# A change to a kernel

A Trainium2 kernel in raw Bass. Each change is traced through the code before it is run; then its result is given, and at the end why.

## The inputs

From the reference program:

~~~python
D_MODEL = 1024
BATCH = 1
SEQ = 256
DEPTH = 2
GRID_W = 64
CTX_LEN = 256
D_FF = ((8 * D_MODEL // 3 + 255) // 256) * 256
HALF_STEP = 0.5
N_MOD = 9
RMS_EPS = 1e-6
NEG_INF = -1e30
CONV_CH = D_MODEL // 4
CONV_K = 3
POOL_CH = D_MODEL // 4
POOL_WINDOWS = (2, 4, 8, 16)
POOL_GROUP = POOL_CH // 4
NA_HEAD_DIM = 64
NA_CH = D_MODEL // 2
NA_HEADS = NA_CH // NA_HEAD_DIM
NA_KH_MAX = 8
NA_KW = 16
NA_QC = 16
NA_KB = NA_QC + NA_KW - 1
D_MIX = CONV_CH + POOL_CH + NA_CH
OFF_B = CONV_CH
OFF_C = 2 * CONV_CH
OFF_P = 3 * CONV_CH
OFF_Q = 3 * CONV_CH + POOL_CH
OFF_K = OFF_Q + NA_CH
OFF_V = OFF_K + NA_CH
D_IN = OFF_V + NA_CH
HEAD_DIM = 64
SWA_Q_HEADS = 8
SWA_KV_HEADS = 2
SWA_WINDOW = 128
SB_HEADS = 8
SB_Q_BLOCK = 128
MOBA_HEADS = 8
MOBA_BLOCK = 256
MOBA_TOPK = 3
MOBA_Q_CHUNK = 16
BRANCH_WIDTH = 512
N_BRANCHES = 3
D_FF_2 = 2816
CONV_WIDTH = 3
ROPE_THETA = 10000.0
D_IN_2 = sum(IN_SIZES)
_drawn_inputs = setup_inputs
def setup_inputs(seed=0):
    out = dict(first_inputs(seed))
    for name, value in second_inputs(seed + 1).items():
        if name != "x":
            out[name + "_2"] = value
    return out
def setup_inputs(seed=0):
    import zlib
    import numpy as np
    out = dict(_drawn_inputs(seed))
    spreads = {}
    factors = {'b_mod': 2.696,
     'norm_g': 3.592,
     'rpb': 8.0,
     'norm_mix_2': 3.762,
     'sinks_2': 7.261,
     'norm_ffn_2': 2.798,
     'conv_b_2': 5.707,
     'norm_final_2': 2.822}
    for name, (base, spread) in spreads.items():
        noise = np.random.default_rng([zlib.crc32(name.encode()), seed]).standard_normal(out[name].shape)
        drawn = base * np.exp(spread * noise) if base else spread * noise
        out[name] = __import__('jax').numpy.asarray(drawn.astype(out[name].dtype))
    for name, factor in factors.items():
        out[name] = (out[name] * factor).astype(out[name].dtype)
    return out
~~~

## The kernel

This version passes the check below. Parts that the changes do not touch are left out, as marked.

~~~python
import concourse.bass as bass
from concourse import mybir
from contextlib import ExitStack
import numpy as np
F32 = mybir.dt.float32
F32R = mybir.dt.float32r
ALU = mybir.AluOpType
ACT = mybir.ActivationFunctionType
AX = mybir.AxisListType
P = 128
D = 1024
KD = D // P
S = 256
# ... lines 14 to 25 left out
Y_HI = (0, 1, 16, 17, 8, 9, 10, 11)
Y_LO = (2, 3, 18, 19, 12, 13, 14, 15)
Y_ORDER = (4, 5, 6, 0, 1, 2, 3, 7)
Y_JOINT = 3
SLOTS = 4
# ... lines 31 to 37 left out
def constant_table():
    parts = {}
    row = np.arange(P)
    parts["ident"] = np.eye(P)
# ... lines 42 to 47 left out
    parts["rot"] = rot
    parts["tri"] = (row[:, None] >= row[None, :]).astype(float)
    inv = (np.float32(10000.0) ** (-np.arange(0, HD, 2, dtype=np.float32) / np.float32(HD))).astype(np.float32)
    ang = np.arange(S, dtype=np.float32)[None, :] * inv[row % (HD // 2)][:, None]
    parts["cos"] = np.cos(ang.astype(np.float32))
    parts["sin"] = np.sin(ang.astype(np.float32))
    causal = np.where(row[None, :] <= row[:, None], 0.0, NEG)
    parts["m_causal"] = np.concatenate([causal, np.zeros((P, P)), causal], 1)
    parts["m_band"] = np.concatenate([causal, np.where(row[None, :] > row[:, None], 0.0, NEG), causal], 1)
    past = np.where(row[:, None] < row[None, :], 0.0, NEG)
    parts["m_past"] = np.concatenate([past, np.zeros((P, P)), past], 1)
# ... lines 59 to 61 left out
    parts["m_near"] = np.where(ok, 3.0e38, NEG)[:, ::-1]
# ... lines 63 to 67 left out
    parts["inv_count"] = cnt.reshape(P, 2 * S)
    at, cols = 0, {}
    for name, a in parts.items():
        cols[name] = (at, at + a.shape[1])
        at += a.shape[1]
    return np.concatenate([a.astype(np.float32) for a in parts.values()], 1), cols
CONSTS, CONST_COLS = constant_table()
FIRST_COLS = CONST_COLS["ident"][1]
class Phase:
    def __init__(self, kind, n, k, width, source, start, **more):
        self.kind, self.n, self.k, self.width, self.source, self.start = kind, n, k, width, source, start
        self.more = more
        self.quads = more.get("quads") is not None
        self.lead = more.get("quads") or 0
        self.stride = 4
def build_program(nc, x, c, ctx, c_ctx, w_mod, b_mod, norm_g, ffn_w_in, ffn_w_out, w_in, conv_w, pool_w,
                  pool_scale, rpb, w_out, final_g, norm_mix_2, w_in_2, b_gate_2, sinks_2, w_branch_2,
                  w_out_2, norm_ffn_2, w_up_2, conv_w_2, conv_b_2, w_down_2, norm_final_2, consts, out):
    K = 1024
    base = 17 * K
    region = {}
    at = base
    for name, size in (("x", 16 * K), ("h", 32 * K), ("g", 40 * K), ("raw", 16 * K), ("hi", 16 * K), ("lo", 16 * K),
                       ("mod", 16 * K), ("bias", 12 * K), ("vt", 9 * K + 256), ("scr", 16 * K)):
        region[name] = at
        at += size
    top = [at]
    def fixed(name, shape, dt, offset):
        return nc.alloc_sbuf_tensor_at(name, shape, dt, offset=offset)
    def small(name, shape, dt=F32):
        t = fixed(name, shape, dt, top[0])
        top[0] += (int(np.prod(shape[1:])) * 4 + 31) // 32 * 32
        return t
    X = fixed("X", [P, KD, 512], F32, region["x"])
    H_hi = fixed("H_hi", [P, KD, 512], F32R, region["h"])
# ... lines 103 to 108 stand in the diff
    pool_a = fixed("pool_a", [P, 2, 280], F32, region["mod"] + 6 * K)
    pool_b = fixed("pool_b", [P, 2, 280], F32, region["mod"] + 6 * K + 2240)
    pool_c = fixed("pool_c", [P, 2, 2, S], F32, region["mod"] + 6 * K + 4480)
    tokens_in = fixed("tokens_in", [P, 4, D], F32, region["g"])
    rows_in = fixed("rows_in", [P, 6, P], F32, region["g"] + 16 * K)
    bias_t = fixed("bias_t", [P, 8, 6, 64], F32, region["bias"])
    c_pad = fixed("c_pad", [P, KD, 32], F32, region["mod"])
    mod_rows = fixed("mod_rows", [P, QUAD], F32, region["mod"] + 4 * K)
    quad_acc = fixed("quad_acc", [P, 2, QUAD], F32, region["mod"] + 4 * K)
    quad_ring = [fixed("quad_ring0", [P, 4, QUAD], F32, region["vt"]), fixed("quad_ring1", [P, 4, QUAD], F32, region["mod"] + 8 * K)]
    quad_first = [fixed("quad_first0", [P, KD, QUAD], F32, region["h"]), fixed("quad_first1", [P, KD, QUAD], F32, region["h"] + 16 * K),
                  fixed("quad_first2", [P, KD, QUAD], F32, region["g"] + 24 * K)]
    X2 = fixed("X2", [P, KD, S], F32, region["x"] + 24 * K)
    gates = fixed("gates", [P, N_GATE, S], F32, region["x"])
    H2_hi = fixed("H2_hi", [P, KD, S], F32R, region["x"] + 32 * K)
    H2_lo = fixed("H2_lo", [P, KD, S], F32R, region["x"] + 40 * K)
    U2 = fixed("U2", [P, N_QKV, S], F32, region["g"])
    merged = fixed("merged", [P, KD, S], F32, region["g"] + 30 * K)
    T2 = fixed("T2", [P, KD, S], F32, region["g"] + 30 * K)
    T_half = [fixed("T_half0", [P, KD, S], F32, region["g"] + 32 * K), fixed("T_half1", [P, KD, S], F32, region["g"] + 8 * K)]
    XG_hi = fixed("XG_hi", [P, KD, S], F32R, region["mod"])
    XG_lo = fixed("XG_lo", [P, KD, S], F32R, region["mod"] + 8 * K)
# ... lines 131 to 136 stand in the diff
    raw = fixed("raw", [P, SLOTS, 1024], F32, region["raw"])
    w_hi = fixed("w_hi", [P, SLOTS, 1024], F32R, region["hi"])
    w_lo = fixed("w_lo", [P, SLOTS, 1024], F32R, region["lo"])
    vt = fixed("vt", [P, 9 * S], F32, region["vt"])
    probs = fixed("probs", [P, 2, 2, 512], F32, region["scr"])
    probs_t = fixed("probs_t", [P, 2, 2, 512], F32, region["scr"] + 8 * K)
    sil = fixed("sil", [P, 2, 512], F32, region["scr"])
    g32 = fixed("g32", [P, 2, 512], F32, region["scr"] + 4 * K)
    sq = fixed("sq", [P, 2, 512], F32, region["scr"] + 8 * K)
    sq_sum = fixed("sq_sum", [P, 512], F32, region["scr"] + 12 * K)
    rstd_diag = fixed("rstd_diag", [P, 4, P], F32, region["scr"] + 14 * K)
    sb_z = fixed("sb_z", [P, 4, 2, 384], F32, region["scr"])
    sb_e = [fixed(f"sb_e{j}", [P, 2, 384], F32, region["scr"] + 12 * K if j == 3 else region["g"] + (30 + 3 * j) * K)
            for j in range(4)]
    k_swap = fixed("k_swap", [P, S], F32, region["bias"] + 8 * K)
    rope_t = fixed("rope_t", [P, 2, S], F32, region["bias"] + 9 * K)
# ... lines 153 to 159 left out
    modv = small("modv", [P, 6, 3, KD, 2])
# ... lines 161 to 209 left out
    bank = [psum[:, b, :] for b in range(8)]
# ... lines 211 to 214 left out
    def sem(name):
        return nc.alloc_semaphore(name)
# ... lines 217 to 232 left out
    quad_pe = sem("quad_pe")
    quad_step = sem("quad_step")
    quad_rows = sem("quad_rows")
    quad_turned = sem("quad_turned")
    quad_folded = sem("quad_folded")
    quad_moved = sem("quad_moved")
# ... lines 239 to 244 stand in the diff
    conv1_done = sem("conv1_done")
    g_mul_done = sem("g_mul_done")
    conv0_done = sem("conv0_done")
    sq_done = sem("sq_done")
    sq_added = sem("sq_added")
    stat_done = sem("stat_done")
# ... lines 251 to 306 left out
    final_t = sem("final_t")
    final_copy = sem("final_copy")
    final_copy_act = sem("final_copy_act")
    s_store = sem("s_store")
    plan = []
    units = [0]
# ... lines 313 to 318 stand in the diff
        ph.g0 = hidden[0]
        ph.gm0 = hidden[0] - GLU_TILES
        ph.h0 = splits[0] - KD
        if kind == "branch":
            ph.merge0 = 8 * ph.more["layer"]
            ph.h0 = splits[0]
# ... lines 325 to 330 stand in the diff
            ph.quad0 = quads[0] - ph.lead
            quads[0] += n // 4 - ph.lead
        units[0] += n
        if plan and plan[-1][0] == "norm" and plan[-1][1]["kind"] in ("plain", "double"):
            ph.more["raw_first"] = nm = plan[-1][1]
            nm["next"] = ph
        if plan and plan[-1][0] == "norm" and plan[-1][1].get("halves"):
            ph.more["halved"] = nm = plan[-1][1]
            nm["next"] = ph
        moving = more.get("moving", "h")
        follows_norm = bool(plan) and plan[-1][0] == "norm"
        ph.after_store = kind == "store" and bool(plan) and plan[-1][0] == "gemm" and plan[-1][1].kind == "store"
        if moving == "merged" or kind == "store" and follows_norm:
            ph.joint = 3
        elif moving == "g" and k == THIRDS[2] and more["seg"] is None:
            ph.joint = 3
        elif moving == "g" or kind in ("glu", "conv_glu") and follows_norm:
# ... lines 348 to 355 left out
    sets = dict(sq=0, add=0, set=0, root=0, half=0)
    raws = [0]
    rs_count = [0]
    def norm(kind, **more):
        nm = dict(kind=kind, r=n_norm[0], h0=splits[0], a0=affines[0], x0=raws[0], rs0=rs_count[0],
                  sq0=sets["sq"], add0=sets["add"], set0=sets["set"], root0=sets["root"], half0=sets["half"], **more)
        norms.append(nm)
        halves = more.get("halves", False)
        sets["sq"] += 12 if halves else 0 if kind == "first" else KD
        sets["add"] += 9 if halves else 0 if kind == "first" else KD - 2
        sets["set"] += 2 if halves else 1
        sets["root"] += 2 if halves or kind == "double" else 1
        if halves:
# ... lines 369 to 372 left out
            nm["tile"] = T_half[1 if before.more["moving"] == "y" else 0]
# ... lines 374 to 408 left out
    def ffn(width, w1, w2, seg, stats, conv_layer=None, quads_at={}, then_read={}):
        for third, tiles in enumerate(THIRDS):
            gemm("glu" if conv_layer is None else "conv_glu", 2 * tiles, KD, width,
                 pair_source(w1, third), pair=True, layer=conv_layer, third=third, quads=quads_at.get(("glu", third)))
            for read in then_read.get(third, ()):
                plan.append(("mod_read", read))
            gemm("residual", KD, tiles, width, plain_source(w2, 0, third * 8, tiles), seg=seg,
                 stats=stats and third == 2, moving="g", norm_next=n_norm[0], hidden_end=hidden[0],
                 quads=quads_at.get(("residual", third)))
    for layer in range(DEPTH):
        last = layer == DEPTH - 1
        if not last:
            plan.append(("tokens", None))
            norm("first", width=512, seg=0)
            ffn(512, ffn_w_in[layer, 0], ffn_w_out[layer, 0], 0, True,
                quads_at={("glu", 0): 1, ("residual", 0): 0, ("glu", 1): 0, ("residual", 1): 0, ("glu", 2): 0},
                then_read={0: ((0, "gate"),), 2: ((1, "scale"), (1, "gate"), (2, "scale"))})
        else:
            norm("mod", width=512, seg=layer * 3, halves=True)
            ffn(512, ffn_w_in[layer, 0], ffn_w_out[layer, 0], layer * 3, True, quads_at={("glu", 0): 1, ("glu", 1): 0, ("residual", 1): 1},
# ... lines 429 to 431 left out
        norm("mod", width=512, seg=layer * 3 + 1, halves=True)
        if last:
            gemm("store", 4, KD, S, plain_source(w_in[layer], 1024), moving="h", dst="U", f0=8, scale_first=True)
            gemm("store", 4, KD, 512, plain_source(w_in[layer], 1536), moving="h", dst="U", f0=12)
        else:
            gemm("store", 8, KD, 512, plain_source(w_in[layer], 1024), moving="h", dst="U", f0=8, scale_first=True)
        width = S if last else 512
        tiles = (16, 17, 18, 19, 6, 7, 0, 1, 4, 5, 2, 3)
        fill = gemm("fill", 12, KD, width, tile_source(w_in[layer], tiles), moving="h", dst="U", tiles=tiles,
# ... lines 441 to 445 left out
        attend["after"] = gemm("residual", KD, KD, width, plain_source(w_out[layer]), seg=layer * 3 + 1, stats=True,
                               moving="y", norm_next=n_norm[0], attend=attend)
        norm("mod", width=width, seg=layer * 3 + 2, halves=not last)
# ... lines 449 to 451 left out
    for layer in range(DEPTH):
        norm("double" if layer == 0 else "plain", gain=("norm_mix", layer * KD))
        gemm("store", SWA_TILES, KD, S, plain_source(w_in_2[layer]), moving="h", dst="U2", f0=0)
        fill = gemm("fill", N_QKV - SWA_TILES + N_GATE, KD, S, plain_source(w_in_2[layer], SWA_TILES * P), moving="h", dst="U2",
# ... lines 456 to 461 left out
        gemm("residual", KD, KD, S, plain_source(w_out_2[layer]), seg=None, stats=True, moving="merged",
             norm_next=n_norm[0])
        norm("plain", gain=("norm_ffn", layer * KD))
        ffn(S, w_up_2[layer], w_down_2[layer], None, True, conv_layer=layer)
# ... lines 466 to 496 left out
    def block1_items(at_):
        two, layer = at_["streams"] == 2, at_["layer"]
# ... lines 499 to 503 left out
        for q in range(at_["fill"].n):
            parts = at_["fill"].more["widths"][q] // S
# ... lines 506 to 570 left out
    for kind, ph in plan:
# ... lines 572 to 622 left out
    for kind, ph in plan:
# ... lines 624 to 644 left out
        ph = at_["fill"]
# ... lines 646 to 702 left out
        if ph.kind in ("glu",) or (m == "h" and ph.more.get("dst") == "U"):
# ... lines 704 to 714 left out
    def _(sp):
        sp.dma_start(const[:, 0:FIRST_COLS], consts[:, 0:FIRST_COLS]).then_inc(s_ident, 16)
        for p0, tile, n, ap in row_pieces:
            if tile == 0:
                sp.dma_start(rows_in[p0:p0 + n, tile, :], ap).then_inc(s_rows_first, 16)
# ... lines 720 to 727 left out
        def load(ph, i, u):
# ... lines 729 to 731 left out
            kk, cc = weights.shape[1], weights.shape[2]
            at_least(sp, lo_done, t - 3)
            sp.dma_start(raw[:, slot, 0:kk * cc].rearrange("p (k c) -> p k c", c=cc), weights).then_inc(raw_in[slot], 16)
# ... lines 735 to 741 left out
        for kind, ph in plan:
# ... lines 743 to 770 left out
    def _(act):
        def split_ahead(ph, u, i):
# ... lines 773 to 778 left out
            act.activation(w_hi[:, slot, :], raw[:, slot, :], ACT.Copy).then_inc(hi_done, 1)
        for p0, tile, n, ap in late_pieces[:ACT_PIECES]:
            act.dma_start(rows_in[p0:p0 + n, tile, :], ap).then_inc(s_rows, 16)
# ... lines 782 to 793 left out
        def first_split(t):
            act.wait_ge(raw_in[t], 16)
            act.activation(w_hi[:, t, :], raw[:, t, :], ACT.Copy).then_inc(hi_done, 1)
# ... lines 797 to 807 left out
        def square_half(nm, s, k):
# ... lines 809 to 814 left out
            act.activation(sq[:, k % 2, s * S:s * S + S], X[:, k, s * S:s * S + S], ACT.Square).then_inc(sq_done, 1)
# ... lines 816 to 819 left out
        def high_half(nm, s, k):
            seg = nm["seg"]
            act.wait_ge(n_mul, nm["a0"] + KD * s + k + 1)
            act.activation(H_hi[:, k, s * S:s * S + S], nm["tile"][:, k, :], ACT.Identity,
                           bias=modv[:, seg, 0, k, s:s + 1]).then_inc(h_hi_done, 1)
# ... lines 825 to 936 left out
        def hidden_hi(ph, i, e):
            act.wait_ge(g_mul_done, ph.gm0 + 2 * i + e + 1)
            act.activation(G2_hi[:, 2 * i + e, :], g32[:, e, 0:S], ACT.Copy).then_inc(g_hi_done, 1)
# ... lines 940 to 961 left out
        def act_norm(nm):
# ... lines 963 to 990 left out
            elif nm["kind"] == "mod":
                seg = nm["seg"]
# ... lines 993 to 1096 left out
        for kind, ph in plan:
# ... lines 1098 to 1108 left out
    def _(dve):
# ... lines 1110 to 1130 left out
        def dve_gains():
            dve.wait_ge(init_copy, n_row_tiles + 8)
            dve.tensor_tensor(gain2[:, :], vec("final_g", 0, KD), vec("norm_mix", 0, KD), ALU.mult).then_inc(gain_done, 1)
# ... lines 1134 to 1137 left out
        def quad_sums(q, to=None):
# ... lines 1139 to 1142 left out
            dve.tensor_reduce(dst, src, AX.X, ALU.add).then_inc(quad_summed, 1)
# ... lines 1144 to 1164 left out
        def quad_fold(q):
# ... lines 1166 to 1170 left out
            dve.tensor_tensor(quad_cols[0:64, 2, :], quad_cols[0:64, 0, :], quad_cols[0:64, 1, :], ALU.add).then_inc(quad_folded, 1)
# ... lines 1172 to 1180 left out
        def first_split(t):
            dve.wait_ge(hi_done, t + 1)
            dve.tensor_tensor(w_lo[:, t, :], raw[:, t, :], w_hi[:, t, :].bitcast(F32), ALU.subtract).then_inc(lo_done, 1)
# ... lines 1184 to 1232 left out
        def dve_mod(seg, part):
# ... lines 1234 to 1237 left out
            dve.wait_ge(quad_summed, 6 * seg + 2 * a1)
# ... lines 1239 to 1244 left out
            if part == "scale":
                for s in range(2):
                    ins = dve.scalar_tensor_tensor(modv[:, seg, 1, :, s], modv[:, seg, 1, :, s], 1.0,
                                                   vec("norm_g", layer * 24 + i * 8, KD), ALU.add, ALU.mult)
            elif i != 1:
                ins = dve.tensor_scalar(modv[:, seg, 2, :, :], modv[:, seg, 2, :, :], 0.5, None, ALU.mult)
            ins.then_inc(mod_ready, 1)
        def m_of(ph):
            return ph.more.get("moving", "h")
        def spread_raw(ph, u):
# ... lines 1255 to 1257 left out
            dve.tensor_tensor(o, o, spread_copy[:, :], ALU.mult).then_inc(rs_done, 1)
        def raw_low(ph, f):
            nm = ph.more["raw_split"]
            src = X[:, f, 0:S] if nm["kind"] == "double" else X2[:, f, :]
# ... lines 1262 to 1264 left out
            dve.scalar_tensor_tensor(XG_lo[:, f, :], src, gain_of(nm, f), XG_hi[:, f, :].bitcast(F32), ALU.mult, ALU.subtract) \
               .then_inc(xg_lo, 1)
        def evict_half(ph, nm, s, u):
# ... lines 1268 to 1273 left out
            dve.scalar_tensor_tensor(X[:, f, cols], o[:, cols], modv[:, ph.more["seg"], 2, f, s:s + 1], X[:, f, cols],
                                     ALU.mult, ALU.add).then_inc(half_free if s == 0 else acc_free, 1)
        def diag_half(nm, s):
# ... lines 1277 to 1280 left out
            for tb in (2 * s, 2 * s + 1):
                ins = dve.tensor_scalar(rstd_diag[:, tb, :], ident, rstd_tok[:, tb:tb + 1], None, ALU.mult)
            ins.then_inc(diag_done, 1)
        def scale_half(nm, s, k):
            seg = nm["seg"]
            if k == 0:
                dve.wait_ge(rstd_spread, nm["set0"] + s + 1)
                dve.wait_ge(mod_ready, 2 * seg + 1)
            if s == 1:
                dve.wait_ge(h_lo_done, nm["h0"] + k + 1)
            dve.scalar_tensor_tensor(nm["tile"][:, k, :], X[:, k, s * S:s * S + S], modv[:, seg, 1, k, s:s + 1], STATS[s][:, 0:S],
                                     ALU.mult, ALU.mult).then_inc(n_mul, 1)
        def low_half(nm, s, k):
            cols = slice(s * S, s * S + S)
            dve.wait_ge(h_hi_done, nm["h0"] + KD * s + k + 1)
            dve.scalar_tensor_tensor(H_lo[:, k, cols], nm["tile"][:, k, :], modv[:, nm["seg"], 0, k, s:s + 1],
                                     H_hi[:, k, cols].bitcast(F32), ALU.add, ALU.subtract).then_inc(h_lo_done, 1)
# ... lines 1298 to 1322 left out
        def scaled_store(ph, u):
            t = ph.start + u
            dve.wait_ge(acc_done, t + 1)
            dve.tensor_scalar(U[:, ph.more["f0"] + u, 0:ph.width], bank[t % 4][:, 0:ph.width], SCALE, None, ALU.mult) \
               .then_inc(acc_free, 1)
        def scaled_raw(ph, u):
            t = ph.start + u
            dve.wait_ge(acc_done, t + 1)
            dve.tensor_tensor(U2[:, ph.more["f0"] + u, :], bank[t % 4][:, 0:S], spread_copy[:, :], ALU.mult).then_inc(acc_free, 1)
        def dve_gemm(ph):
            k, width = ph.kind, ph.width
            nm_first = ph.more.get("raw_first")
            if nm_first:
                dve.wait_ge(rs_copied, nm_first["x0"] // KD + 1)
            if k == "residual":
# ... lines 1338 to 1340 left out
                if ph.more["seg"] is not None:
                    dve.wait_ge(mod_ready, 2 * ph.more["seg"] + 2)
            def step(i, first, last, n_units=ph.stride):
                raw = first and nm_first is not None
                if raw and k == "conv_glu":
                    spread_raw(ph, 2)
                for u in range(n_units):
                    t = ph.start + u + ph.stride * i
                    if u == 0 and quad_before(ph, i, first) is not None:
                        quad_reduce(quad_before(ph, i, first))
                    if quad_now(ph, i, first) is not None:
                        early = first and k == "residual"
                        for part in {0: (0, 1), 1: ()}.get(u, (u,)) if early else (u,):
# ... lines 1354 to 1359 left out
                    if k == "glu":
                        if v >= 2:
# ... lines 1362 to 1365 left out
                            dve.tensor_tensor(g32[:, v - 2, 0:width], bank[b][:, 0:width], sil[:, v - 2, 0:width],
                                              ALU.mult).then_inc(acc_free, 2)
                    elif k == "conv_glu":
# ... lines 1369 to 1375 left out
                        dve.scalar_tensor_tensor(dst[:, 1:S], bank[b][:, 0:S - 1],
                                                 vec("conv_w_2", (layer * 3 + 1) * 2 * FT + f), dst[:, 1:S],
                                                 ALU.mult, ALU.add).then_inc(conv1_done, 1)
                        dve.wait_ge(conv1_done, m + 1)
                        dve.scalar_tensor_tensor(dst[:, 2:S], bank[b][:, 0:S - 2],
                                                 vec("conv_w_2", layer * 3 * 2 * FT + f), dst[:, 2:S],
                                                 ALU.mult, ALU.add).then_inc(acc_free, 1)
                        if u >= 2:
                            dve.wait_ge(acc_free, t + 1)
                            dve.wait_ge(silu_done, ph.g0 + 2 * i + u - 1)
                            dve.tensor_tensor(g32[:, u - 2, 0:S], g32[:, u - 2, 0:S], sil[:, u - 2, 0:S], ALU.mult) \
                               .then_inc(g_mul_done, 1)
# ... lines 1388 to 1393 stand in the diff
                            for s in range(width // S):
                                cols = slice(s * S, s * S + S)
                                ins = dve.scalar_tensor_tensor(X[:, f, cols], bank[b][:, cols],
                                                               modv[:, ph.more["seg"], 2, f, s:s + 1], X[:, f, cols],
                                                               ALU.mult, ALU.add)
                            ins.then_inc(acc_free, 1)
                        if "raw_split" in ph.more and not (first and u == 0):
                            raw_low(ph, f - 1)
                    elif k == "store" and first and ph.more.get("scale_first"):
# ... lines 1403 to 1412 left out
                    elif k == "branch":
# ... lines 1414 to 1418 left out
                        if i == 0:
                            dve.tensor_tensor(m, bank[b][:, :], g, ALU.mult).then_inc(acc_free, 1)
                        else:
                            dve.tensor_tensor(tmp, bank[b][:, :], g, ALU.mult).then_inc(acc_free, 1)
                            dve.wait_ge(acc_free, t + 1)
                            dve.tensor_tensor(m, m, tmp, ALU.add).then_inc(merge_step, 1)
                            dve.wait_ge(merge_step, ph.merge0 + 4 * (i - 1) + u + 1)
                    if u == 1 and quad_before(ph, i, first) is not None:
# ... lines 1427 to 1440 left out
        def dve_norm_stats(nm):
            r, width = nm["r"], stat_width(nm)
            if nm.get("halves"):
# ... lines 1444 to 1448 left out
            if nm["kind"] == "double":
                dve.wait_ge(stat_done, nm["set0"] + 1)
                dve.tensor_scalar(rstd_tok[:, 2:4], STAT[:, 0:2], EPS, None, ALU.mult).then_inc(rstd_done, 1)
                dve.wait_ge(rstd_done, nm["root0"] + 1)
                dve.tensor_tensor(rstd_tok[:, 2:4], rstd_tok[:, 2:4], STAT[:, 2:4], ALU.add).then_inc(stat_mixed, 1)
# ... lines 1454 to 1458 left out
            for tb in range(width // P):
                ins = dve.tensor_scalar(rstd_diag[:, tb, :], ident, rstd_tok[:, tb:tb + 1], None, ALU.mult)
            ins.then_inc(diag_done, 1)
        def dve_norm(nm):
            width, kind = nm.get("width", S), nm["kind"]
            if nm.get("halves"):
# ... lines 1465 to 1477 left out
            if kind == "final":
                dve.wait_ge(rstd_done, nm["root0"] + 1)
                for fh in range(2):
                    dve.wait_ge(final_t, 2)
                    dve.tensor_scalar(tokens_out[:, 0, fh * 512:fh * 512 + 512], bank[4 + fh][:, :], rstd_tok[:, 0:1], None,
                                      ALU.mult).then_inc(final_copy, 1)
                return
            dve.wait_ge(rstd_spread, nm["set0"] + 1)
            if kind == "mod":
                dve.wait_ge(mod_ready, 2 * nm["seg"] + 1)
                seg = nm["seg"]
                for k in range(KD + 2):
                    if k < KD:
                        dve.scalar_tensor_tensor(T1[:, k, 0:S], X[:, k, 0:S], modv[:, seg, 1, k, 0:1], STAT[:, 0:S],
                                                 ALU.mult, ALU.mult).then_inc(n_mul, 1)
                    if k >= 2:
                        dve.wait_ge(h_hi_done, nm["h0"] + k - 1)
                        dve.scalar_tensor_tensor(H_lo[:, k - 2, 0:S], T1[:, k - 2, 0:S], modv[:, seg, 0, k - 2, 0:1],
                                                 H_hi[:, k - 2, 0:S].bitcast(F32), ALU.add, ALU.subtract).then_inc(h_lo_done, 1)
            else:
                dve.tensor_copy(spread_copy[:, :], spread_of(nm)).then_inc(rs_copied, 1)
                for k in range(KD):
# ... lines 1500 to 1507 left out
                    src = X[:, k, 0:S] if kind == "double" else X2[:, k, :]
                    dve.scalar_tensor_tensor(T2[:, k, :], src, gain_of(nm, k), spread_of(nm), ALU.mult, ALU.mult).then_inc(n_mul, 1)
        def dve_renorm():
            for k in range(KD):
                dve.scalar_tensor_tensor(X2[:, k, :], X[:, k, 0:S], vec("final_g", k), STAT[:, 0:S],
                                         ALU.mult, ALU.mult).then_inc(final_mul, 1)
        def dve_conv_in(mx):
# ... lines 1515 to 1517 left out
            dve.tensor_tensor(U[:, 0:2, 0:w], U[:, 4:6, 0:w], U[:, 0:2, 0:w], ALU.mult).then_inc(mix_dve, 1)
            for j in range(2):
# ... lines 1520 to 1522 left out
                dve.scalar_tensor_tensor(y[:, :, 1:S], z[:, :, 0:S - 1], vec("conv_w", layer * 6 + j), y[:, :, 1:S],
                                         ALU.mult, ALU.add).then_inc(mix_dve, 1)
                dve.wait_ge(mix_dve, d0 + 2 * j + 2)
                dve.scalar_tensor_tensor(y[:, :, 0:S - 1], z[:, :, 1:S], vec("conv_w", layer * 6 + 4 + j), y[:, :, 0:S - 1],
                                         ALU.mult, ALU.add).then_inc(mix_dve, 1)
        def dve_conv_out(mx):
# ... lines 1529 to 1532 left out
            dve.tensor_tensor(y, y, U[:, 2:4, 0:w], ALU.mult).then_inc(mix_dve, 1)
# ... lines 1534 to 1564 left out
        def dve_rope_add(at_, r):
# ... lines 1566 to 1568 left out
            dve.tensor_tensor(U2[:, t0:t0 + w, :], U2[:, t0:t0 + w, :], rope_t[:, 0:w, :], ALU.add).then_inc(rope_dve, 1)
        def dve_swap(at_):
# ... lines 1571 to 1573 left out
            if at_["layer"] == 0:
                dve.wait_ge(s_small, 16 + 64 * DEPTH)
                dve.tensor_scalar(sink[:, :], sink[:, :], -1.0, None, ALU.mult).then_inc(sink_neg, 1)
                dve.wait_ge(sink_neg, 1)
        def dve_scores(at_, j):
            n, c0, what, pair = j["n"], j["c0"], j["what"], j["pair"]
            dve.wait_ge(sc_done, n + 1)
            if what == "near":
# ... lines 1582 to 1584 left out
                dve.tensor_tensor(score2[:, :, 0:S].rearrange("p e (r k) -> p e r k", k=64),
                                  score2[:, :, 0:S].rearrange("p e (r k) -> p e r k", k=64),
                                  mirrored(bias_t[:, 2 * pair:2 * pair + 2, rr:rr + 4, :]),
                                  ALU.add).then_inc(mask_done, 1)
                dve.wait_ge(mask_done, j["masked"])
                dve.tensor_reduce(neg_max[:, c0:c0 + 2], score2, AX.X, ALU.max, negate=True).then_inc(max_done, 1)
# ... lines 1591 to 1661 left out
        def dve_attend(at_):
            for what, arg in at_["items"]:
                if what == "unit":
                    q, part, parts = arg
# ... lines 1666 to 1697 left out
        for kind, ph in plan:
# ... lines 1699 to 1714 left out
    def _(pool):
# ... lines 1716 to 1720 left out
        for p0, tile, n, ap in late_pieces[ACT_PIECES:]:
            pool.dma_start(rows_in[p0:p0 + n, tile, :], ap).then_inc(s_rows_late, 16)
# ... lines 1723 to 1734 left out
        def square_sum(r, width):
            nm = norms[r]
            at_least(pool, stat_done, nm["set0"])
            for k in range(1, KD - 1):
# ... lines 1739 to 1741 left out
                pool.tensor_tensor(sq_sum[:, 0:width], sq[:, 0, 0:width] if k == 1 else sq_sum[:, 0:width],
                                   sq[:, k % 2, 0:width], ALU.add).then_inc(sq_added, 1)
        def square_sum_halves(nm):
# ... lines 1745 to 1751 left out
            for s in range(2):
                cols = slice(s * S, s * S + S)
                for k in range(4, KD - 1):
                    pool.wait_ge(sq_done, nm["sq0"] + 4 * s + k + 1)
                    pool.wait_ge(sq_added, nm["add0"] + 3 * s + k - 1)
                    pool.tensor_tensor(sq_sum[:, cols], sq_sum[:, cols], sq[:, k % 2, cols], ALU.add).then_inc(sq_added, 1)
        def pool_gemm(ph):
            k, width = ph.kind, ph.width
            if k in ("glu", "conv_glu"):
                hi, lo = (G_hi, G_lo) if k == "glu" else (G2_hi, G2_lo)
# ... lines 1762 to 1768 left out
            elif k == "residual" and ph.more["stats"]:
                nm = ph.more.get("raw_split")
# ... lines 1771 to 1781 left out
        def pool_mixers(mx):
# ... lines 1783 to 1790 left out
            for s in range(streams):
# ... lines 1792 to 1797 left out
                for g, (left, right, lo_, hi_) in enumerate(((1, 0, 1, 280), (1, 1, 2, 279), (2, 2, 4, 277), (4, 4, 8, 272))):
                    step(pool.tensor_tensor(dst[:, :, lo_:hi_], src[:, :, lo_ - left:hi_ - left],
                                           src[:, :, lo_ + right:hi_ + right], ALU.add))
                    rows_ = slice(HD * (g % 2), HD * (g % 2) + HD)
                    step(pool.tensor_tensor(pool_c[rows_, s, g // 2, :], dst[rows_, g // 2, pad:pad + S], ic[rows_, g // 2, :],
                                           ALU.mult))
# ... lines 1804 to 1806 left out
        def pool_rope(r):
# ... lines 1808 to 1810 left out
            pool.tensor_tensor(U2[:, t0:t0 + w, :], U2[:, t0:t0 + w, :], cos, ALU.mult).then_inc(rope_pool, 1)
        def pool_norm(nm):
            kind, width = nm["kind"], nm.get("width", S)
# ... lines 1814 to 1821 left out
        for kind, ph in plan:
# ... lines 1823 to 1840 left out
    def _(pe):
# ... lines 1842 to 1885 left out
                        pe.wait_ge(quad_first_in[q][half], 16)
                        pe_quad(q, half, quad_first[q][:, 4 * half:4 * half + 4, :])
                else:
                    pe_ring_quad(q)
                pe_quad_turn(q)
        spread_read = []
# ... lines 1892 to 1897 stand in the diff
            pe.matmul(o, wl, xh, start=False, stop=False)
            return pe.matmul(o, wh, xl, start=False, stop=stop)
        def residual_halves(ph):
            nm, kk = ph.more["halves"], ph.k
            for s in range(2):
                cols = slice(s * S, s * S + S)
                for u in range(4):
# ... lines 1905 to 1914 left out
                    for k in range(kk):
                        if ph.more["moving"] == "y":
                            xh, xl = U_r[:, Y_HI[k], cols], U_r[:, Y_LO[k], cols]
                        else:
                            xh, xl = G_hi[:, k, cols], G_lo[:, k, cols]
                        ins = product(bank[b][:, cols], b, k, xh, xl, k == 0, k == kk - 1)
# ... lines 1921 to 1984 left out
        def raw_units(ph, n, nm):
            kk = ph.k
            def raw_product(v, k):
                b = (ph.start + v) % 4
                return product(bank[b][:, 0:S], b, k, XG_hi[:, k, :], XG_lo[:, k, :], k == 0, k == kk - 1)
            for v in range(n):
# ... lines 1991 to 1994 left out
                for k in range(kk - 2):
# ... lines 1996 to 1999 left out
            for k in range(kk - 2, kk):
                pe.wait_ge(xg_lo, nm["x0"] + k + 1)
                for v in range(n):
                    ins = raw_product(v, k)
                    if k == kk - 1:
                        ins.then_inc(acc_done, 1)
        def pe_gemm(ph):
            width, kk = ph.width, ph.k
            m = ph.more.get("moving", "h")
            if ph.kind == "branch":
                pe.wait_ge(o_done, ph.more["outs"])
            def step(i, first, last, n_units=ph.stride):
                raw = ph.more.get("raw_first") if first else None
                if ph.kind == "branch":
                    xh, xl = O_hi, O_lo
                elif raw:
                    xh, xl = XG_hi, XG_lo
                elif m != "y":
                    xh, xl = moving_of(ph)
                for u in range(n_units):
# ... lines 2020 to 2024 left out
                    if "ends" in ph.more:
                        for f in FINAL_TURNS.get(4 * i + u, ()):
                            final_turn(f)
                    if joint and u == 0 and raw:
                        raw_units(ph, joint, raw)
                        continue
                    if joint and u == 0:
                        if m == "g":
                            pe.wait_ge(acc_free, ph.start - 2)
                            if ph.more["seg"] is not None:
                                pe.wait_ge(silu_done, ph.more["hidden_end"])
                            order = [(v, k) for v in range(joint) for k in range(kk - 2)] + \
                                    [(v, k) for k in range(kk - 2, kk) for v in range(joint)]
                        else:
                            at_least(pe, acc_free, ph.start - (1 if m == "merged" else 0))
                            order = [(v, k) for k in range(kk) for v in range(joint)]
                        for v, k in order:
                            if k == 0:
                                pe.wait_ge(lo_done, t + v + 1)
                            if v == 0:
                                pe.wait_ge(*moving_wait(ph, k))
                            if m == "g" and v == 2 and k == 0:
# ... lines 2047 to 2055 stand in the diff
                    if u < joint:
                        continue
                    if first and m == "y" and u < Y_JOINT:
                        continue
                    pe.wait_ge(lo_done, t + 1)
                    if first and ph.kind == "branch":
                        value = ph.start - (1 if v == 0 else 0)
# ... lines 2063 to 2069 left out
                    if ph.kind == "branch":
                        for half in range(2):
                            for k in range(kk):
                                wh = w_hi[:, b, k * 256 + half * P:k * 256 + half * P + P]
                                wl = w_lo[:, b, k * 256 + half * P:k * 256 + half * P + P]
                                o = bank[b][:, half * S:half * S + S]
                                pe.matmul(o, wh, xh[:, 4 * i + k, :], start=k == 0, stop=False)
                                pe.matmul(o, wl, xh[:, 4 * i + k, :], start=False, stop=False)
                                ins = pe.matmul(o, wh, xl[:, 4 * i + k, :], start=False, stop=k == kk - 1)
                    elif m == "y":
                        for k in range(kk):
                            ins = y_product(ph, bank[b], b_w, k, k == 0, k == kk - 1)
                    else:
                        for k in range(kk):
                            if v == 0 and (first and moving_wait(ph, k) or after_raw(ph, i)):
# ... lines 2085 to 2090 stand in the diff
                    ins.then_inc(acc_done, 1)
            n4, left = phase_steps(ph)
            if ph.kind == "branch":
                for i in range(n4):
                    step(i, i == 0, i == n4 - 1)
            elif "raw_first" in ph.more and n4 > 2:
# ... lines 2097 to 2187 left out
        def pe_unit(at_, q, part, parts):
# ... lines 2189 to 2191 left out
            xh, xl = (H_hi, H_lo) if at_["block"] == 1 else (H2_hi, H2_lo)
# ... lines 2193 to 2195 left out
            for k in range(KD // parts * part, KD // parts * (part + 1)):
                wh, wl = (w[:, t % SLOTS, k * P:k * P + P] for w in (w_hi, w_lo))
                o = bank[q % 2][:, 0:width]
                pe.matmul(o, wh, xh[:, k, 0:width], start=k == 0, stop=False)
                pe.matmul(o, wl, xh[:, k, 0:width], start=False, stop=False)
                ins = pe.matmul(o, wh, xl[:, k, 0:width], start=False, stop=k == KD - 1)
            if part == parts - 1:
# ... lines 2203 to 2219 left out
        def pe_scores(at_, j):
# ... lines 2221 to 2235 left out
            for q0, a, b, k0 in segs:
                for e in range(2):
                    rows_ = slice(HD * e, HD * e + HD)
                    if at_["block"] == 1:
                        q, kk = U[rows_, 8 + pair, q0:q0 + P], U[rows_, 12 + pair, k0:k0 + b - a]
                    elif what == "swa":
                        q = U2[rows_, pair, q0:q0 + P]
                        kk = (U2[rows_, 4, 0:b - a] if pair // 2 == e else k_swap[rows_, 0:b - a])
                    else:
                        q, kk = U2[rows_, 18 + pair, q0:q0 + P], U2[rows_, 22 + pair, 0:b - a]
# ... lines 2246 to 2347 left out
        for kind, ph in plan:
# ... lines 2349 to 2378 left out
~~~

## The check

Each version is built for the chip and then run in the instruction-level simulator with its race detector on. The run must end, and the outputs must be finite and agree with the reference within bounds. A version can fail by a data race, a semaphore race, a deadlock, NaN or inf, wrong values, a read of memory that it has not written, or a refusal by the build. The simulator fills memory that was never written with NaN and refuses most reads of bytes that still belong to an earlier tile.

## Change 1, to the kernel above

~~~diff
--- before.py
+++ after.py
@@ -103,6 +103,7 @@
     H_lo = fixed("H_lo", [P, KD, 512], F32R, region["h"] + 16 * K)
     G_hi = fixed("G_hi", [P, 8, 512], F32R, region["g"])
     G_lo = fixed("G_lo", [P, 8, 512], F32R, region["g"] + 16 * K)
+    G_both = fixed("G_both", [P, 2, 8, 512], F32R, region["g"])
     U = fixed("U", [P, N_IN, 512], F32, region["g"])
     U_r = fixed("U_r", [P, N_IN, 512], F32R, region["g"])
     T1 = fixed("T1", [P, KD, 512], F32, region["g"])
@@ -131,6 +132,7 @@
     spread_copy = fixed("spread_copy", [P, S], F32, region["bias"] + 10 * K)
     G2_hi = fixed("G2_hi", [P, 8, S], F32R, region["g"])
     G2_lo = fixed("G2_lo", [P, 8, S], F32R, region["g"] + 8 * K)
+    G2_both = fixed("G2_both", [P, 2, 8, S], F32R, region["g"])
     O_hi = fixed("O_hi", [P, 12, S], F32R, region["mod"])
     O_lo = fixed("O_lo", [P, 12, S], F32R, region["mod"] + 12 * K)
     tokens_out = fixed("tokens_out", [P, 2, D], F32, region["g"] + 16 * K)
@@ -239,6 +241,7 @@
     quad_summed = sem("quad_summed")
     mod_ready = sem("mod_ready")
     mod_step = sem("mod_step")
+    parts_added = sem("parts_added")
     silu_done = sem("silu_done")
     g_hi_done = sem("g_hi_done")
     g_lo_done = sem("g_lo_done")
@@ -313,6 +316,7 @@
     hidden = [0]
     quads = [START_QUADS]
     splits = [0]
+    parts = [0]
     GLU_TILES = 2 * DEPTH * FT
     def gemm(kind, n, k, width, source, **more):
         ph = Phase(kind, n, k, width, source, units[0], **more)
@@ -325,6 +329,10 @@
             splits[0] += KD
         if kind in ("glu", "conv_glu"):
             hidden[0] += n // 2
+        ph.two = width == S and kind == "residual" and more.get("moving") == "g" and not more["stats"]
+        ph.p0 = parts[0]
+        if ph.two:
+            parts[0] += n
         before = [p for what, p in plan if what == "gemm"][-1:]
         ph.pend = before[0].quad0 + before[0].n // 4 - 1 if before and before[0].quads else None
         if ph.quads:
@@ -1388,6 +1396,13 @@
                     elif k == "residual":
                         f = 4 * i + u
                         dve.wait_ge(acc_done, t + 1)
+                        if ph.two and ph.more["seg"] is None:
+                            dve.tensor_tensor(X2[:, f, :], bank[b][:, S:2 * S], X2[:, f, :], ALU.add).then_inc(parts_added, 1)
+                            dve.wait_ge(parts_added, ph.p0 + f + 1)
+                        elif ph.two:
+                            dve.scalar_tensor_tensor(X[:, f, 0:S], bank[b][:, S:2 * S], modv[:, ph.more["seg"], 2, f, 0:1],
+                                                     X[:, f, 0:S], ALU.mult, ALU.add).then_inc(parts_added, 1)
+                            dve.wait_ge(parts_added, ph.p0 + f + 1)
                         if ph.more["seg"] is None:
                             dve.tensor_tensor(X2[:, f, :], bank[b][:, 0:S], X2[:, f, :], ALU.add).then_inc(acc_free, 1)
                         else:
@@ -1892,6 +1907,14 @@
         def y_product(ph, o, slot, k, start, stop):
             xh, xl = U_r[:, Y_HI[k], 0:ph.width], U_r[:, Y_LO[k], 0:ph.width]
             return product(o[:, 0:ph.width], slot, k, xh, xl, start, stop)
+        def two_part(ph, b, k):
+            both = G_both if ph.more["seg"] is not None else G2_both
+            wh, wl = (w[:, b, k * P:k * P + P] for w in (w_hi, w_lo))
+            if k == 0:
+                pe.matmul(bank[b][:, :], wh, both[:, :, k, 0:S], start=True, stop=False)
+                return pe.matmul(bank[b][:, 0:S], wl, both[:, 0, k, 0:S], start=False, stop=False)
+            pe.matmul(bank[b][:, 0:S], wl, both[:, 0, k, 0:S], start=False, stop=False)
+            return pe.matmul(bank[b][:, :], wh, both[:, :, k, 0:S], start=False, stop=k == ph.k - 1)
         def product(o, slot, k, xh, xl, start, stop):
             wh, wl = (w[:, slot, k * P:k * P + P] for w in (w_hi, w_lo))
             pe.matmul(o, wh, xh, start=start, stop=False)
@@ -2047,9 +2070,12 @@
                                 pe.wait_ge(acc_free, ph.start - 1)
                             wh, wl = (w[:, (b + v) % 4, k * P:k * P + P] for w in (w_hi, w_lo))
                             o = bank[(b + v) % 4][:, 0:width]
-                            pe.matmul(o, wh, xh[:, k, 0:width], start=k == 0, stop=False)
-                            pe.matmul(o, wl, xh[:, k, 0:width], start=False, stop=False)
-                            ins = pe.matmul(o, wh, xl[:, k, 0:width], start=False, stop=k == kk - 1)
+                            if ph.two:
+                                ins = two_part(ph, (b + v) % 4, k)
+                            else:
+                                pe.matmul(o, wh, xh[:, k, 0:width], start=k == 0, stop=False)
+                                pe.matmul(o, wl, xh[:, k, 0:width], start=False, stop=False)
+                                ins = pe.matmul(o, wh, xl[:, k, 0:width], start=False, stop=k == kk - 1)
                             if k == kk - 1:
                                 ins.then_inc(acc_done, 1)
                         continue
@@ -2085,6 +2111,9 @@
                                 pe.wait_ge(*moving_wait(ph, k))
                             wh, wl = w_hi[:, b_w, k * P:k * P + P], w_lo[:, b_w, k * P:k * P + P]
                             o = bank[b][:, 0:width]
+                            if ph.two:
+                                ins = two_part(ph, b, k)
+                                continue
                             pe.matmul(o, wh, xh[:, k, 0:width], start=k == 0, stop=False)
                             pe.matmul(o, wl, xh[:, k, 0:width], start=False, stop=False)
                             ins = pe.matmul(o, wh, xl[:, k, 0:width], start=False, stop=k == kk - 1)
~~~

### Trace

1. The diff, hunk by hunk.
- `G_both` [P,2,8,512] F32R at `region["g"]`, and `G2_both` [P,2,8,S] at the same base: views, no new space.
- Semaphore `parts_added` and counter `parts`.
- `gemm` sets `ph.two` and `ph.p0`, and adds n to `parts`.
- DVE residual eviction: an added op reads `bank[b][:, S:2 * S]`, updates X2 or X, increments `parts_added`, then a wait.
- PE: new `two_part`, writing `bank[b]` columns 0:512 and 0:256 from `w_hi`, `w_lo` and the views.
- Joint loop and ordinary loop call `two_part` when `ph.two`.

2. Which phases are `two`? The condition is width 256, kind residual, moving "g" and no stats. `ffn` passes `stats=stats and third == 2`, so thirds 0 and 1 qualify at width S. The printed `ffn(S, w_up_2[layer], w_down_2[layer], None, True, ...)` gives four such phases, seg None. A width-S ffn with a seg would fall in lines 449-451, left out; the seg arm is traced too. `more["stats"]` is passed by every residual that moves "g", and the test short-circuits otherwise, so no missing key arises. Among the residuals that move "g", the `halves` ones are tied to the norm that follows, hence to third 2; thirds 0 and 1 are followed by a glu gemm.

3. Do the views cover the right bytes? One partition of `G_hi` is 8*512*4 = 16384 bytes, and `G_lo` starts at g + 16K. In `G_both` index 1 of the second dim starts 16384 bytes in: equal to `G_lo`. `G2_hi` is 8*256*4 = 8192 bytes and `G2_lo` is at g + 8K: equal. `both[:, 1, 7, 0:S]` ends inside `G2_lo`. The partition is still dim 0, and the later step of 2048 elements (4096 for `G_both`) remains inside the view's own row, so the SBUF page's warning about steps of whole rows is not met.

4. Who writes those bytes? Nothing writes under the name `G2_both`. `hidden_hi` writes `G2_hi[:, 2 * i + e, :]` with a Copy, and the low half goes to `G2_lo` on the pool (`hi, lo = (G2_hi, G2_lo)`); its body is left out. Both writers' tensors are F32R at the same addresses, so the values are what the old products read. Would the view be taken as unwritten, or as unrounded? The memory filled with NaN is physical memory, and these bytes hold data. How the builder treats an F32R view without a producer under its own name is not printed; that stays as a small residual risk of a refusal.

5. Is the wait early enough, since the first matmul now reads hi and lo together? In the joint loop `pe.wait_ge(*moving_wait(ph, k))` comes before the product at v = 0, for each k. The old code issued wh*xh, wl*xh, wh*xl after that one wait, so the wait already had to cover both halves of tile k. The ordinary loop has `if v == 0 and (first and moving_wait(ph, k) or after_raw(ph, i))` before the added branch. k = 0 and a middle k = 3 touch exactly tile k of each half. The rows between are stepped over by the pattern: tiles 6 and 7 may still be in production while k = 0 runs, but their bytes are not named.

6. `two_part` arithmetic. k = 0: `bank[b][:, :]` gets wh*hi in 0:256 and wh*lo in 256:512, start True; wl*hi adds into 0:256. k = 3: wl*hi adds to 0:256, then wh*[hi|lo] adds to all 512. At k = kk-1 the last matmul covers 512 with stop. The Trainium skill's PSUM page says a first matmul clears the bits of the whole 2 KiB bank, and a later one adds where the bit is set. Only one start occurs per bank group, and it sets all 512 columns, so neither half loses its partial sum. Output is 512 fp32 = 2048 bytes, one bank; moving is 2*256 = 512, the limit. A 3-D moving pattern against a 2-D output has equal element counts; the encoding on the SBUF page allows later dims.

7. Weights' slot against bank. The ordinary loop had weights from `b_w` and bank `b`; `two_part(ph, b, k)` uses b for both. Could they differ? The lines assigning b and b_w (2020-2024) are left out. The joint loop indexes bank and weights alike by `(b + v) % 4`; `pe_unit` takes weights from `t % SLOTS` with SLOTS = 4; DVE takes `bank[t % 4]`, and the branch arm reads weights from b. For a residual with t = start + u + 4i both come to t % 4 on all the printed evidence.

8. Joint order. For m "g" the order is k 0..kk-3 for each v, then the last two k for each v. Bank v sees k = 0 first and kk-1 last, so start and stop fall correctly, and `ins` is the stop matmul carrying `acc_done`. Bank reuse: v 0 and 1 wait `acc_free` >= start-2, v = 2 waits start-1. The banks were last held by units start-4, start-3 and start-2; those counts cover them where seg is None, and with a seg the count together with the `silu_done` wait does. The wider write reaches the same banks, so no new bank is entered.

9. DVE. f = 4i+u runs 0..7. First phase: p0 = 0, waits 1, 2, ..., 8; the second has p0 = 8 and waits 9..16; with n = KD = 8 and phases taken in plan order the counts agree. First op: `bank[b][:, S:2 * S]` plus X2, one PSUM input and one SBUF input, legal. The vector page says same-engine order does not make a read after write safe; `dve.wait_ge(parts_added, ph.p0 + f + 1)` stands before the second op rereads X2. Only DVE increments and waits on it, with nothing cleared, so another increment cannot satisfy a wait.

10. Could PE overwrite the upper half while the first op reads it? `acc_free` is incremented by the second op, which starts after the first has completed through `parts_added`. One increment per unit remains, so later counts on `acc_free` keep their meaning. The seg arm uses `modv[:, seg, 2, f, 0:1]` as the old op did, after the `mod_ready` wait at phase start; width // S = 1, so s = 0 matches.

11. Values: part0 = hi*wh + hi*wl, part1 = lo*wh, both added with the same factor. That is the old sum in another rounding order. A WAR hazard on the g tiles by the next glu rests on `acc_done`, which still follows the last read in each unit.

12. Weighing. No certain fault appears. The riskiest new access is the combined read `both[:, :, k, 0:S]`, closed by the `moving_wait` line preceding it; the reread of X2 is closed by the `parts_added` wait. What remains is a builder rule on the aliasing F32R view or the 3-D operand, and the unseen b and b_w. The forecast is that the version should pass.

Verdict before the run: it passes the check (chance of passing: 85 in 100).

### Result

The version read memory that it had not written, or went out of bounds.

~~~text
RuntimeError: Attempt to read data for sbuf tensor G_both_54 (id: 11) accessed memory that's potentially conflicting with
  - G_hi_52 (line 96, 
~~~

## Trying a fix

The message, cut inside its list, says that a read named `G_both_54` touched bytes held under `G_hi_52`. `two_part` reads `both[:, :, k, 0:S]`, while the hidden values are written under `G_hi` and, likely, `G_lo`. Change 1 allocated `G_both` as a third tensor over those addresses. Step 4 noticed that the view has no producer of its own, but expected at worst a refusal by the builder. The simulator follows the tensor that owns the bytes, so equal addresses and dtype do not suffice. `G2_both` over `G2_hi` and `G2_lo` has the same slip, since `hidden_hi` writes `G2_hi`. Writers and readers need one allocation per pair. Making the half names slices of the combined tensor supplies that at the declarations, without touching any writer, address or wait.

~~~diff
--- before.py
+++ after.py
@@ -102,7 +102,7 @@
     H_hi = fixed("H_hi", [P, KD, 512], F32R, region["h"])
     H_lo = fixed("H_lo", [P, KD, 512], F32R, region["h"] + 16 * K)
-    G_hi = fixed("G_hi", [P, 8, 512], F32R, region["g"])
-    G_lo = fixed("G_lo", [P, 8, 512], F32R, region["g"] + 16 * K)
     G_both = fixed("G_both", [P, 2, 8, 512], F32R, region["g"])
+    G_hi = G_both[:, 0, :, :]
+    G_lo = G_both[:, 1, :, :]
     U = fixed("U", [P, N_IN, 512], F32, region["g"])
     U_r = fixed("U_r", [P, N_IN, 512], F32R, region["g"])
@@ -131,7 +131,7 @@
     XG_lo = fixed("XG_lo", [P, KD, S], F32R, region["mod"] + 8 * K)
     spread_copy = fixed("spread_copy", [P, S], F32, region["bias"] + 10 * K)
-    G2_hi = fixed("G2_hi", [P, 8, S], F32R, region["g"])
-    G2_lo = fixed("G2_lo", [P, 8, S], F32R, region["g"] + 8 * K)
     G2_both = fixed("G2_both", [P, 2, 8, S], F32R, region["g"])
+    G2_hi = G2_both[:, 0, :, :]
+    G2_lo = G2_both[:, 1, :, :]
     O_hi = fixed("O_hi", [P, 12, S], F32R, region["mod"])
     O_lo = fixed("O_lo", [P, 12, S], F32R, region["mod"] + 12 * K)
~~~

Every write of a hidden tile and every read of it now goes through the same allocation, at the same addresses as before. Slicing a slice already works for `bank[b][:, cols]`. The remaining risks are a left-out use that needs a tensor handle, a race detector that takes the strided read by its whole span while later tiles are being written, and a fault in the split product that the refusal hid. None shows in the printed lines, so a pass is likely. Chance of passing: 82 in 100.

The patched version passed the check.

The run confirms that the one-allocation form of both pairs passes, the split product with it (not run on a chip). It does not prove the `G2_both` hunk alone. Addresses, order and waits are as in the failing version, so the patch quiets the check while the program does the same; it gives up nothing of the change. That "every write" and "every read" of a hidden tile goes through it rests partly on left-out lines.

## Why change 1 failed

The rule that decides the case is the check's own: it refuses most reads of bytes that still belong to an earlier tile, and the message applies it to tensors placed by `fixed` that overlap. Before the change, `residual_halves` read these tiles as `G_hi[:, k, cols], G_lo[:, k, cols]`, the names that were written; the gemm loops take theirs from `moving_of`, whose body is left out. By the code a chip would read the same bytes after the same waits; only the checker objects (not run on a chip).

The trace in hindsight. Step 4 reached the place and closed it wrongly. It asked whether the view would count as unwritten, and answered "The memory filled with NaN is physical memory, and these bytes hold data." That answers only the NaN half of the check. The other half, a refused read of bytes that still belong to an earlier tile, was in the check's own text and was not applied to tensors that overlap. What was left was called a small risk of a refusal by the build, which is the wrong kind of failure. Step 1 had already called `G_both` and `G2_both` views, though `fixed` allocates each as a tensor of its own. Step 12 named the right read and called it closed by the `moving_wait` line, but a wait does not change which tensor holds the bytes.

Step 2 left open whether a phase with a seg is `two`. The message settles it: `two_part` takes `G_both` only where `seg` is not None.

To carry over. When a change reads existing bytes through a newly allocated overlapping tensor, check that the writers write through that same tensor or a slice of it. Equal addresses, dtype and semaphore order do not satisfy this simulator.
